# A change to a kernel

A Trainium2 kernel in raw Bass. Each change is traced through the code before it is run; then its result is given, and at the end why.

## The inputs

From the reference program:

~~~python
D_MODEL = 1024
BATCH = 1
SEQ = 512
DEPTH = 1
DEC_BATCH = 8
DEC_SEQ = 4
PAST_LEN = 4096
PAGE_SIZE = 128
MIX_WIDTH = D_MODEL
HGRN_WIDTH = MIX_WIDTH // 2
HGRN_HEADS = 4
HGRN_HEAD_DIM = HGRN_WIDTH // HGRN_HEADS
HGRN_KEY_DIM = 128
HGRN_KEY_WIDTH = HGRN_HEADS * HGRN_KEY_DIM
CONV_DIM = MIX_WIDTH - HGRN_WIDTH
CONV_GROUPS = 8
CONV_K = 3
IN_SIZES = [HGRN_KEY_WIDTH, HGRN_KEY_WIDTH, HGRN_WIDTH, HGRN_WIDTH,
            CONV_DIM, CONV_DIM, CONV_DIM]
N_IN = sum(IN_SIZES)
N_EXPERTS = 16
N_EXPERT_GROUPS = 4
EXPERTS_PER_GROUP = N_EXPERTS // N_EXPERT_GROUPS
TOP_K = 2
EXPERT_FF = 512
CHUNK = 64
ALPHA = (2 * DEPTH) ** 0.25
BETA = (8 * DEPTH) ** -0.25
LN_EPS = 1e-5
RMS_EPS = 1e-6
kernel_name = "hgrn2_shortconv_parallel_moe_decoder_step"
_drawn_inputs = setup_inputs
def setup_inputs(seed: int = 0) -> dict:
    key = jax.random.key(seed)
    ks = jax.random.split(key, 20)
    nrm = jax.random.normal
    f32 = jnp.float32
    return {
        "x_prompt": nrm(ks[0], (BATCH, SEQ, D_MODEL), f32),
        "x_sample": nrm(ks[1], (DEC_BATCH, DEC_SEQ, D_MODEL), f32),
        "state_hgrn": 0.5 * nrm(ks[2], (DEPTH, DEC_BATCH, HGRN_HEADS, HGRN_KEY_DIM, HGRN_HEAD_DIM), f32),
        "state_conv": nrm(ks[3], (DEPTH, DEC_BATCH, CONV_K - 1, CONV_DIM), f32),
        "w_in": nrm(ks[4], (DEPTH, D_MODEL, N_IN), f32) * D_MODEL ** -0.5,
        "w_out": nrm(ks[5], (DEPTH, MIX_WIDTH, D_MODEL), f32) * (MIX_WIDTH ** -0.5 * BETA),
        "lower_bounds": nrm(ks[6], (DEPTH, HGRN_KEY_WIDTH), f32),
        "hgrn_norm_g": 1.0 + 0.02 * nrm(ks[7], (DEPTH, HGRN_WIDTH), f32),
        "conv_w": nrm(ks[8], (DEPTH, CONV_K, CONV_DIM), f32) * CONV_K ** -0.5,
        "conv_norm_g": 1.0 + 0.02 * nrm(ks[9], (DEPTH, CONV_DIM), f32),
        "ln1_g": 1.0 + 0.02 * nrm(ks[10], (DEPTH, D_MODEL), f32),
        "ln1_b": 0.02 * nrm(ks[11], (DEPTH, D_MODEL), f32),
        "ln2_g": 1.0 + 0.02 * nrm(ks[12], (DEPTH, D_MODEL), f32),
        "ln2_b": 0.02 * nrm(ks[13], (DEPTH, D_MODEL), f32),
        "w_router": nrm(ks[14], (D_MODEL, N_EXPERTS), f32) * D_MODEL ** -0.5,
        "router_bias": 0.01 * nrm(ks[15], (N_EXPERTS,), f32),
        "w_gate": nrm(ks[16], (DEPTH, N_EXPERTS, D_MODEL, EXPERT_FF), f32) * D_MODEL ** -0.5,
        "w_up": nrm(ks[17], (DEPTH, N_EXPERTS, D_MODEL, EXPERT_FF), f32) * D_MODEL ** -0.5,
        "w_down": nrm(ks[18], (DEPTH, N_EXPERTS, EXPERT_FF, D_MODEL), f32) * (EXPERT_FF ** -0.5 * BETA),
    }
def setup_inputs(seed=0):
    import zlib
    import numpy as np
    out = dict(_drawn_inputs(seed))
    spreads = {}
    factors = {'ln2_g': 8.329, 'ln2_b': 7.927, 'router_bias': 3.388, 'hgrn_norm_g': 4.1}
    for name, (base, spread) in spreads.items():
        noise = np.random.default_rng([zlib.crc32(name.encode()), seed]).standard_normal(out[name].shape)
        drawn = base * np.exp(spread * noise) if base else spread * noise
        out[name] = __import__('jax').numpy.asarray(drawn.astype(out[name].dtype))
    for name, factor in factors.items():
        out[name] = (out[name] * factor).astype(out[name].dtype)
    return out
~~~

## The kernel

This version passes the check below. Parts that the changes do not touch are left out, as marked.

~~~python
from contextlib import ExitStack
import numpy as np
import concourse.bass as bass
from concourse import mybir
F32 = mybir.dt.float32
F32R = mybir.dt.float32r
U8 = mybir.dt.uint8
I32 = mybir.dt.int32
BF16 = mybir.dt.bfloat16
U32 = mybir.dt.uint32
ALU = mybir.AluOpType
ACT = mybir.ActivationFunctionType
AX = mybir.AxisListType.X
P = 128
D = 1024
KT = D // P
SEQ, DB, DS = 512, 8, 4
NS = DB * DS
T = SEQ + NS
HT = T // 2
NTT = (T + P - 1) // P
H = 4
NC = SEQ // P
LEVELS = 7
SLEVELS = 2
CW = 256
N_IN = 3584
NCH = N_IN // CW
NWO = D // CW
UW = 2 + SEQ + DB * (2 + DS)
E, TOPG, FF = 16, 4, 512
NRAW = 8
RING = 4
NOV = 8
NBLK = E + NOV
ALPHA = float(2 ** 0.25)
LN_EPS, RMS_EPS = 1e-5, 1e-6
ORDER = [("f", 2), ("f", 3), ("q", 0), ("q", 1), ("v", 4), ("v", 5), ("gc", 10), ("gc", 11),
# ... lines 39 to 46 left out
BY_DVE = ("cx", "gb")
# ... lines 48 to 57 stand in the diff
    c[:, C_ID:C_ID + P] = np.eye(P)
# ... lines 59 to 63 left out
    c[:, C_RST:C_RST + T] = np.where(t < SEQ, t % P != 0, (t - SEQ) % DS != 0)
# ... lines 65 to 70 stand in the diff
    s[:, SM_VAL:SM_VAL + NTT] = (np.arange(NTT)[None, :] * P + p[:, None]) < T
# ... lines 72 to 79 left out
def build(nc, a):
    ctx = ExitStack()
    def sem(name):
        return ctx.enter_context(nc.semaphore(name))
    with ctx:
        x1_dram = nc.dram_tensor("x1_by_token", (T, D), F32, kind="Internal").ap()
        yg_dram = nc.dram_tensor("y_by_slot", (NBLK * P, D), F32, kind="Internal").ap()
        FW = 35472
        FA = ctx.enter_context(nc.sbuf_tensor("FA", [P, FW], F32))
        RA = ctx.enter_context(nc.sbuf_tensor("RA", [P, 68 * 256], F32R))
        masks = ctx.enter_context(nc.sbuf_tensor("masks", [P, LEVELS * P], U8))
        itab = ctx.enter_context(nc.sbuf_tensor("itab", [P, 16], I32))
        ids = ctx.enter_context(nc.sbuf_tensor("ids", [P, NBLK], I32))
        slot_i = ctx.enter_context(nc.sbuf_tensor("slot_i", [P, 2 * NTT], I32))
        bank = [ctx.enter_context(nc.psum_tensor(f"bank{i}", [P, 512], F32)) for i in range(8)]
        def fa(off, n):
            return FA[:, off:off + n]
        const = fa(0, C_N)
        ident, tri = const[:, C_ID:C_ID + P], const[:, C_TRI:C_TRI + P]
        ones = const[:, C_ONE:C_ONE + P]
# ... lines 100 to 106 stand in the diff
        s0_decay = fa(o_small + 88 + H * NC, DB * H)
        rt = fa(o_small + 136, 464)
        assert o_small + 600 <= 2048
        K = 256
# ... lines 111 to 120 left out
        Z0 = Q0 + 3 * H * T
        z = heads(Z0)
        yc = heads(Z0)
        E0 = Z0 + H * T
# ... lines 125 to 128 left out
        U0 = AT0 + H * NC * P + H * NS
# ... lines 130 to 145 left out
        xr = fa(E0, NTT * D).rearrange("p (t n) -> p t n", t=NTT)
# ... lines 147 to 158 left out
        xg = [fa(56 * K, D), fa(60 * K, D)]
# ... lines 160 to 171 stand in the diff
        s_id, s_w0, s_h0, s_l0 = sem("ident_in"), sem("w0_first_half_in"), sem("hi_first_half"), sem("lo_first_half")
# ... lines 173 to 179 left out
        s_zero, s_fill = sem("zero_tile"), sem("slots_filled")
        s_abs, s_lnf, s_b = sem("abs_z"), sem("ln1p"), sem("b_ready")
        s_d, s_e, s_z, s_p, s_pc = sem("exponent"), sem("decay"), sem("decayed_qk"), sem("pairs"), sem("pairs_used")
        s_ps = sem("sample_pairs_used")
# ... lines 184 to 190 stand in the diff
        s_csq, s_cms, s_crt, s_crc, s_cbc = (sem("conv_squares"), sem("conv_mean_square"), sem("conv_root"),
                                             sem("conv_reciprocal"), sem("conv_scale_spread"))
        s_cf, s_ch, s_cl = sem("conv_row_f32"), sem("conv_row_hi"), sem("conv_row_lo")
        s_hg, s_sg = sem("o_gain_in"), sem("silu_g_scaled")
        s_qm = sem("q_masked")
        s_osq, s_red, s_ort, s_on, s_ot, s_oh_, s_ol = (sem("o_squares"), sem("o_mean_square"), sem("o_root"), sem("o_normed"),
                                                       sem("o_transposed"), sem("o_hi"), sem("o_lo"))
        s_xr, s_lnp, s_lnp2, s_wr = sem("residual_in"), sem("ln1_params_in"), sem("ln2_params_in"), sem("router_in")
        s_xr0 = sem("residual_zeroed")
        s_w, s_wc = sem("mix_out"), sem("mix_added")
# ... lines 201 to 206 left out
        m_raw = [sem(f"moe_raw_in{i}") for i in range(NRAW)]
        m_xg = [sem(f"moe_x_in{i}") for i in range(2)]
        m_t, m_th, m_tl = sem("moe_x_transposed"), sem("moe_xT_hi"), sem("moe_xT_lo")
        m_hi, m_lo, m_use = sem("moe_hi"), sem("moe_lo"), sem("moe_chunk_used")
        m_sg, m_h, m_ht, m_hh, m_hl = sem("moe_silu"), sem("moe_h"), sem("moe_h_transposed"), sem("moe_hT_hi"), sem("moe_hT_lo")
# ... lines 212 to 218 stand in the diff
# ... lines 219 to 242 left out
        def x_place(m):
            n = P if m % NTT < 4 else NS
            c0 = P if m == 2 * NTT - 1 else 0
            return bank[x_bank(m)][:, c0:c0 + 4 * n]
        def sum_banks(tt):
# ... lines 248 to 259 stand in the diff
        ra = lambda i: rt[:, 88 + i * NE:88 + (i + 1) * NE]
        t3 = lambda v: v.rearrange("p (t e) -> p t e", t=NTT)
        t4 = lambda v: v.rearrange("p (x e) -> p x e", e=TOPG)
        r_l, r_p, r_o1, r_o2 = ra(0), ra(1), ra(2), ra(3)
# ... lines 264 to 269 stand in the diff
            return bank[((7, 4, 5, 0, 3), (6, 7, 4, 5, 0))[half][tt]]
# ... lines 271 to 289 left out
        def count_of(bi, j):
            if isinstance(bi, int) and bi == 0:
                return {0: 1, 1: 2, 4: 3, 5: 4}[j]
            if isinstance(bi, int) and bi == E:
                return 6 * E - 2 + j - 1
            return 6 * bi + j - 1
# ... lines 296 to 318 left out
        def _(sp):
# ... lines 320 to 360 left out
            sp.wait_ge(s_o, NTT)
            sp.wait_ge(s_xr0, 1)
            sp.dma_start(xr[:, 0:4, :], a["x_prompt"][0].rearrange("(t p) n -> p t n", p=P)).then_inc(s_xr, 16)
# ... lines 364 to 370 stand in the diff
            sp.dma_start(a["out_hgrn_sample"][0].rearrange("b h k v -> k b h v"), s0).then_inc(s_sto, 16)
            for i, name in ((2, "ln2_g"), (3, "ln2_b")):
                sp.dma_start(ln[:, i, :], a[name].broadcast_to([P, D])).then_inc(s_lnp2, 16)
# ... lines 374 to 380 left out
            def load(n, src):
                slot, _ = raw_place(n)
# ... lines 383 to 396 stand in the diff
            load(1, source(1, 0, None))
# ... lines 398 to 400 left out
            for tt in range(NTT):
# ... lines 402 to 421 stand in the diff
                        with sp.If(v < n_over):
                            e = sp.value_load(itab[0:1, bass.ds(v + 1, 1)], min_val=0, max_val=E - 1)
                            for o, j in enumerate(OV_ORDER):
                                sp.wait_ge(m_lo, 6 * E + 6 * v + o + 1 - NRAW)
# ... lines 426 to 440 left out
        def _(pool):
# ... lines 442 to 450 stand in the diff
# ... lines 451 to 500 left out
            def store(bi, par):
                pool.wait_ge(m_ya, bi + 1)
                pool.wait_ge(m_yd, bi + 1)
                pool.dma_start(y_slot[bi], ysb[par]).then_inc(m_st[par], 16)
            def step(bi, par):
                pool.wait_ge(m_t, bi)
# ... lines 507 to 518 stand in the diff
                for v in range(NOV):
# ... lines 520 to 538 stand in the diff
            def link(ins):
                chain[0] += 1
                ins.then_inc(s_ac, 1)
                act.wait_ge(s_ac, chain[0])
# ... lines 543 to 590 left out
            for o in range(NCH + 1):
# ... lines 592 to 619 left out
                if o == NCH:
                    for g in range(2):
                        act.wait_ge(s_cms, g + 1)
                        nc.scalar.activation(r_conv[:, g * HT:(g + 1) * HT], bank[6 + g][0:8, 0:HT], ACT.Sqrt,
                                             bias=eps_rms[0:8, :], scale=1.0 / 64).then_inc(s_crt, 1)
            evacuate(NCH - 1)
# ... lines 626 to 631 stand in the diff
                rows = P if tt < 4 else NS
                act.wait_ge(s_o, i + 1)
# ... lines 634 to 644 stand in the diff
# ... lines 645 to 701 left out
            def y_half(bi, par):
                act.wait_ge(m_use, down_count(bi))
                if not (isinstance(bi, int) and bi < 2):
                    act.wait_ge(m_st[par], store_count(bi, par))
                nc.scalar.activation(ysb[par][:, 0:512], bank[5][:, :], ACT.Copy).then_inc(m_ya, 1)
            def step(bi, par, s=None, i=0):
                first, last = isinstance(bi, int) and bi == 0, isinstance(bi, int) and bi == E - 1
                after = None if s is None else s + 1
                if not first:
                    mhi(bi, 2, s, i)
                    h_hi(bi - 1)
                    mhi(bi, 3, s, i)
                if not first:
                    mhi(bi, 4, s, i)
                    silu(bi)
                mhi(bi, 5, s, i)
                if first:
                    silu(bi)
                if not last:
                    mhi(bi + 1, 0, after, i)
                if last:
                    mhi(E, 2)
                if not first:
                    y_half(bi - 1, 1 - par)
                if not last:
                    x_hi(bi + 1, 1 - par)
# ... lines 728 to 734 stand in the diff
                    step(RING * i + s, s % 2, s, i)
# ... lines 736 to 741 left out
            with act.If(0 < n_over):
                with act.Fori(0, NOV // RING) as i:
                    for r in range(RING):
                        v, par = RING * i + r, r % 2
                        with act.If(v < n_over):
                            x_hi(E + v, par)
                            for s in range(6):
# ... lines 749 to 753 left out
                                nc.scalar.activation(split[s % 3][0], raw[place], ACT.Copy).then_inc(m_hi, 1)
                                if s == 3:
                                    act.wait_ge(m_use, 6 * E + 6 * v + 2)
# ... lines 757 to 770 stand in the diff
        @block.vector
        def _(dve):
            tt_, ts_, stt = nc.vector.tensor_tensor, nc.vector.tensor_scalar, nc.vector.scalar_tensor_tensor
            chain = [0]
            def link(ins):
                chain[0] += 1
                ins.then_inc(s_dv, 1)
# ... lines 778 to 783 stand in the diff
# ... lines 784 to 900 left out
            for c in range(NC):
# ... lines 902 to 905 left out
                else:
                    dve.wait_ge(s_st, c)
                    for h in range(H):
                        last = stt(state[:, c, h, :], state[:, c - 1, h, :], p_decay[:, h, c:c + 1], pb[:, h * P:(h + 1) * P],
                                   ALU.mult, ALU.add)
# ... lines 911 to 922 stand in the diff
# ... lines 923 to 925 left out
                nc.vector.tensor_reduce(ss[0:rows, 4 * i:4 * i + 4], o_sq[i % 2][0:rows, :].rearrange("p (h v) -> p h v", h=H),
                                        AX, ALU.add).then_inc(s_red, 1)
# ... lines 928 to 943 left out
            def ln_out(tt):
# ... lines 945 to 947 left out
                stt(xr[:, tt, :], xr[:, tt, :], rt[:, tt:tt + 1], ln[:, 1, :], ALU.mult, ALU.add).then_inc(s_x1, 1)
            def add_mix(half, tt):
                rows = P if tt < 4 else NS
                n = NTT * half + tt + 1
# ... lines 952 to 958 stand in the diff
# ... lines 959 to 989 left out
            base, nb, before, over = rb(360, NE), rb(440, 32), rb(472, E), rb(504, NE)
            more = rb(664, 4 * E).rearrange("p (e j) -> p e j", e=E)
# ... lines 992 to 997 stand in the diff
# ... lines 998 to 1010 left out
            link(tt_(pv[:, :, 5:6], p4[:, :, 1:2], p4[:, :, 2:3], ALU.add))
# ... lines 1012 to 1031 stand in the diff
            link(nc.vector.reciprocal(tf[:, 8:8 + NTT], tf[:, 8:8 + NTT]))
# ... lines 1033 to 1037 left out
            link(tt_(more, cnt.unsqueeze(2).broadcast_to([P, E, 4]), full, ALU.is_gt))
# ... lines 1039 to 1046 stand in the diff
            both = rt[:, 88 + 2 * NE:88 + 4 * NE].rearrange("p (n x) -> p n x", n=2)
# ... lines 1048 to 1065 left out
            def overflow_table():
# ... lines 1067 to 1071 left out
# ... lines 1072 to 1077 stand in the diff
                tt_(sl[1], raw[n], f(sl[0]), ALU.subtract).then_inc(m_lo, 1)
            def mlo(bi, j, s=None, i=0):
                place, _ = raw_place(count_of(bi if s is None else s, j) - 1, i)
                dve.wait_ge(m_hi, count_of(bi, j))
                sl = split[split_slot(bi, j)]
                tt_(sl[1], raw[place], f(sl[0]), ALU.subtract).then_inc(m_lo, 1)
            def x_lo(bi, par):
                for c in range(2):
                    dve.wait_ge(m_th, 2 * bi + c + 1)
                    tt_(xgT[par][1][:, 4 * c:4 * c + 4, :], bank[c][:, :].rearrange("p (k t) -> p k t", k=4),
                        f(xgT[par][0][:, 4 * c:4 * c + 4, :]), ALU.subtract).then_inc(m_tl, 1)
# ... lines 1089 to 1092 left out
            def y_half(bi, par):
                dve.wait_ge(m_use, down_count(bi))
                if not (isinstance(bi, int) and bi < 2):
                    dve.wait_ge(m_st[par], store_count(bi, par))
                nc.vector.tensor_copy(ysb[par][:, 512:D], bank[6][:, :]).then_inc(m_yd, 1)
# ... lines 1098 to 1103 left out
            def step(bi, par, s=None, i=0):
                first, last = isinstance(bi, int) and bi == 0, isinstance(bi, int) and bi == E - 1
                after = None if s is None else s + 1
                if not first:
                    mlo(bi, 2, s, i)
                    h_lo(bi - 1)
                    mlo(bi, 3, s, i)
                if not first:
                    mlo(bi, 4, s, i)
                mlo(bi, 5, s, i)
                if not last:
                    mlo(bi + 1, 0, after, i)
                if last:
                    mlo(E, 2)
                if not first:
                    y_half(bi - 1, 1 - par)
                if not last:
                    x_lo(bi + 1, 1 - par)
                if first:
                    hidden(bi)
                if not last:
                    mlo(bi + 1, 1, after, i)
                if not first:
                    hidden(bi)
# ... lines 1128 to 1135 stand in the diff
            with dve.Fori(0, (E - 4) // RING) as i:
                for s in range(3, 3 + RING):
                    step(RING * i + s, s % 2, s, i)
# ... lines 1139 to 1147 stand in the diff
                        v, par = RING * i + r, r % 2
                        with dve.If(v < n_over):
                            x_lo(E + v, par)
                            for s in range(6):
# ... lines 1152 to 1154 left out
                                tt_(split[s % 3][1], raw[raw_place(6 * E + 6 * r + s)[0]], f(split[s % 3][0]), ALU.subtract).then_inc(m_lo, 1)
                                if s == 3:
                                    dve.wait_ge(m_ht, E + v)
                                    dve.wait_ge(m_use, 6 * E + 6 * v + 4)
# ... lines 1159 to 1172 stand in the diff
                sums = [bank[i][0:rows, :] for i in sum_banks(tt)]
                out = xr[0:rows, tt, :]
                dve.wait_ge(s_sum, tt + 1)
# ... lines 1176 to 1191 left out
        def _(pe):
# ... lines 1193 to 1367 left out
            def mix(half, conv, tt):
                c = 2 * half + (0 if conv else 1)
# ... lines 1370 to 1375 stand in the diff
                                  start=(conv and kt == 0 and i == 0), stop=(not conv and kt == 3 and i == 2))
                last.then_inc(s_w, 1)
            def sample_updates(h):
                pe.wait_ge(s_vm, h + 1)
                for g in range(2):
                    if h:
# ... lines 1382 to 1388 stand in the diff
# ... lines 1389 to 1391 left out
            pe.wait_ge(s_ol, 1)
# ... lines 1393 to 1499 left out
            def step(bi, par):
                first, last = isinstance(bi, int) and bi == 0, isinstance(bi, int) and bi == E - 1
                pe.wait_ge(m_tl, 2 * bi + 2)
                if not first:
                    pe.wait_ge(m_sg, bi)
                gate_up(bank[2], par, split_slot(bi, 0), 0, count_of(bi, 0))
                if not first:
                    h_turn(bi - 1)
                gate_up(bank[2], par, split_slot(bi, 1), 1, count_of(bi, 1))
                if not first:
                    down_ready(bi - 1)
                    down(2, 0, count_of(bi, 2))
                    down(0, 1, count_of(bi, 3))
                if not last:
# ... lines 1514 to 1523 stand in the diff
# ... lines 1524 to 1531 left out
            with pe.If(0 < n_over):
                with pe.Fori(0, NOV // 2) as i:
                    for par in range(2):
                        v = 2 * i + par
                        with pe.If(v < n_over):
# ... lines 1537 to 1547 left out
# ... lines 1548 to 1573 stand in the diff
# ... lines 1574 to 1589 left out
~~~

## The check

Each version is built for the chip and then run in the instruction-level simulator with its race detector on. The run must end, and the outputs must be finite and agree with the reference within bounds. A version can fail by a data race, a semaphore race, a deadlock, NaN or inf, wrong values, a read of memory that it has not written, or a refusal by the build. The simulator fills memory that was never written with NaN and refuses most reads of bytes that still belong to an earlier tile.

## Change 1, to the kernel above

~~~diff
--- before.py
+++ after.py
@@ -48,10 +48,12 @@
 FIRST_LEVEL_STEP = 5
 LAST_UNITS = [(True, 0), (True, 1), (False, 0), (False, 1), (True, 2), (False, 2), (True, 3), (False, 3), (True, 4), (False, 4)]
 C_ID, C_TRI, C_ONE, C_SEL, C_RST, C_SM = 0, 128, 256, 384, 416, 416 + T
-C_QM = C_SM + 90
+C_QM = C_SM + 96
 C_IO = C_QM + DB * NS
 C_N = C_IO + P
-SM_E16, SM_G4, SM_VAL, SM_SEQ, SM_TOK, SM_BLK = 0, 16, 20, 25, 33, 38
+SM_E16, SM_G4, SM_VAL, SM_SEQ, SM_TOK, SM_BLK, SM_POS, SM_LEFT = 0, 16, 20, 25, 33, 38, 64, 80
+def expert_at(s, i=0):
+    return 4 * (s % 4) + s // 4 + i
 def constants():
     p = np.arange(P)
     c = np.zeros((P, C_N), np.float32)
@@ -65,6 +67,9 @@
     s = c[:, C_SM:]
     s[:, SM_E16:SM_E16 + E] = E - np.arange(E)
     s[:, SM_BLK:SM_BLK + NBLK + 1] = P * np.arange(NBLK + 1)
+    for pos in range(E):
+        s[:, SM_POS + expert_at(pos)] = P * pos
+        s[:, SM_LEFT + expert_at(pos)] = E - pos
     s[:, SM_TOK:SM_TOK + NTT] = np.arange(NTT)[None, :] * P + p[:, None]
     c[:, C_IO:C_IO + P] = np.arange(P)[None, :]
     s[:, SM_G4:SM_G4 + TOPG] = TOPG - np.arange(TOPG)
@@ -100,7 +105,7 @@
         groups = const[:, C_SEL:C_SEL + 32].rearrange("p (j g) -> p j g", j=4)
         reset = const[:, C_RST:C_RST + T]
         groups_t = const[0:8, C_RST:C_RST + 4 * P].rearrange("p (j c) -> p j c", j=4)
-        small = const[:, C_SM:C_SM + 90]
+        small = const[:, C_SM:C_SM + 96]
         o_small = C_N
         params = fa(o_small, 88)
         p_decay = fa(o_small + 88, H * NC).rearrange("p (h c) -> p h c", h=H)
@@ -160,12 +165,17 @@
         wr = fa(Z0, KT * E).rearrange("p (k e) -> p k e", k=KT)
         silu_g, hbuf = fa(64 * K, 512), fa(66 * K, 512)
         ysb = [fa(U0, D), fa(U0 + D, D)]
-        diag = fa(Z0, (1 + 2 * NTT) * P).rearrange("p (i r) -> p i r", i=1 + 2 * NTT)
+        y_a01 = fa(Z0, 2 * D).rearrange("p (t n) -> p t n", t=2)
+        G0 = E0 + NTT * D
+        g_tok = fa(G0, NTT * P).rearrange("p (t r) -> p t r", t=NTT)
+        g_last = fa(G0 + NTT * P, T)
+        assert G0 + NTT * P + T <= U0
         y_a, y_b = fa(8 * K, NTT * D).rearrange("p (t n) -> p t n", t=NTT), \
             fa(28 * K, NTT * D).rearrange("p (t n) -> p t n", t=NTT)
         split = [[RA[:, (8 * (2 * s + w)) * K:(8 * (2 * s + w) + 8) * K] for w in range(2)] for s in range(3)]
         xT = [RA[:, 32 * K + w * KT * T:32 * K + (w + 1) * KT * T].rearrange("p (k t) -> p k t", k=KT)
               for w in range(2)]
+        x_tail = RA[:, 66 * K:68 * K].rearrange("p (k t) -> p k t", k=KT)
         xgT = [[RA[:, (48 + 8 * par + 4 * w) * K:(52 + 8 * par + 4 * w) * K].rearrange("p (k t) -> p k t", k=KT)
                 for w in range(2)] for par in range(2)]
         hT = [RA[:, (64 + 2 * w) * K:(66 + 2 * w) * K].rearrange("p (k t) -> p k t", k=4) for w in range(2)]
@@ -184,7 +194,7 @@
         s_qx, s_kx = sem("q_decayed"), sem("k_decayed")
         s_cb, s_cbt, s_cbo, s_cbs = sem("conv_tail"), sem("conv_tail_t"), sem("conv_tail_out"), sem("conv_state_stored")
         s_kt, s_ktc = sem("k_transposed"), sem("k_token_major")
-        s_su, s_st, s_o, s_oc = sem("state_update"), sem("state_ready"), sem("o_made"), sem("o_copied")
+        s_su, s_st, s_o = sem("state_update"), sem("state_ready"), sem("o_made")
         s_vm, s_sus, s_s0n, s_sto = sem("v_masked"), sem("sample_update"), sem("sample_state"), sem("sample_states_stored")
         s_stp = sem("prompt_state_stored")
         s_selt, s_sel = sem("groups_transposed"), sem("groups_t_ready")
@@ -212,7 +222,12 @@
         m_ya, m_yd = sem("moe_y_act"), sem("moe_y_dve")
         m_st = [sem(f"moe_y_stored{i}") for i in range(2)]
         s_ga = [[sem(f"rows_gathered{i}_{n}") for n in range(2)] for i in range(NTT)]
-        s_diag, s_sum, s_fvar, s_fstd, s_fg = (sem("gate_diagonals"), sem("final_sum"), sem("final_var"), sem("final_std"),
+        s_st14 = sem("moe_y_of_block_14_stored")
+        s_sort, s_gtt, s_gc = sem("slots_in_order"), sem("last_gates_transposed"), sem("last_gates_copied")
+        s_scaled = sem("term_scaled_by_pool")
+        s_bs = sem("second_term_scaled")
+        s_xa, s_xbd, s_xbp = sem("first_term_added"), sem("second_term_by_dve"), sem("second_term_by_pool")
+        s_sum, s_fvar, s_fstd, s_fg = (sem("final_sum"), sem("final_var"), sem("final_std"),
                                                sem("final_scaled"))
         s_fr, s_fs, s_yp, s_y1, s_out = (sem("final_reciprocal"), sem("final_normed"), sem("final_out_by_pool"),
                                          sem("final_out_by_dve"), sem("out_stored"))
@@ -248,12 +263,18 @@
             return ((0, 1), (2, 3), (4, 7), (5, 6), (0, 1))[tt]
         def chunk_weights(s, w):
             return split[s][w].rearrange("p (k n) -> p k n", k=KT)
+        def rows_of(tt):
+            return P if tt < 4 else NS
+        def y_of(tt, n):
+            if n == 0:
+                return y_a01[:, tt, :] if tt < 2 else y_a[0:rows_of(tt), tt - 2, :]
+            return y_b[0:rows_of(tt), tt, :]
         def tok(tt):
             return slice(tt * P, min((tt + 1) * P, T))
         NP_LEVELS = (LEVELS + 1) * H
         OV_ORDER = (0, 1, 4, 5, 2, 3)
         mv1 = rt[:, 8:8 + 2 * NTT].rearrange("p (t s) -> p t s", s=2)
-        eps_rms, eps_ln = rt[:, 20:21], rt[:, 21:22]
+        eps_rms, eps_ln, eps_out = rt[:, 20:21], rt[:, 21:22], rt[:, 22:23]
         shift = rt[:, 128:128 + NTT]
         stats = rt[:, 24:24 + 12 * NTT].rearrange("p (t s) -> p t s", t=NTT)
         NE = NTT * E
@@ -264,6 +285,7 @@
         R0 = Z0 + KT * E
         rb = lambda i, n: fa(R0 + i, n)
         gw = rt[:, 408:418]
+        gs_lo, gs_hi = rt[:, 418:423], rt[:, 423:428]
         def o_bank(tt):
             return bank[6] if tt == NTT - 1 else bank[tt]
         def w_bank(half, tt):
@@ -364,7 +386,7 @@
             sp.dma_start(xr[0:NS, 4, :], a["x_sample"].rearrange("b t n -> (b t) n")).then_inc(s_xr, 16)
             for i, name in enumerate(("ln1_g", "ln1_b")):
                 sp.dma_start(ln[:, i, :], a[name].broadcast_to([P, D])).then_inc(s_lnp, 16)
-            sp.wait_ge(s_cl, 4)
+            sp.wait_ge(s_cl, 5)
             sp.dma_start(wr, a["w_router"].rearrange("(k p) e -> p k e", p=P)).then_inc(s_wr, 16)
             sp.dma_start(rt[:, 448:464], a["router_bias"].unsqueeze(0).broadcast_to([P, E])).then_inc(s_wr, 16)
             sp.wait_ge(s_s0n, 2 * H)
@@ -383,14 +405,14 @@
                 sp.dma_start(raw[slot], src).then_inc(m_raw[slot], 16)
             def source(j, e, ep):
                 return gu_src(0, e, j) if j < 2 else d_src(ep, j - 2) if j < 4 else gu_src(1, e, j - 4)
-            def moe_loads(bi, s, chunks=range(6)):
+            def moe_loads(bi, s, chunks=range(6), i=0):
                 for j in chunks:
                     sp.wait_ge(m_lo, count_of(bi, j) - NRAW)
-                    load(count_of(s, j) - 1, source(j, bi, bi - 1))
+                    load(count_of(s, j) - 1, source(j, expert_at(s, i), expert_at(s - 1, i)))
             sp.wait_ge(s_sto, 16)
             load(3, source(5, 0, None))
-            load(4, source(0, 1, 0))
-            load(5, source(1, 1, 0))
+            load(4, source(0, expert_at(1), 0))
+            load(5, source(1, expert_at(1), 0))
             sp.wait_ge(s_lo, NCH + NWO - 2)
             load(0, source(0, 0, None))
             sp.wait_ge(s_lo, NCH + NWO - 1)
@@ -402,20 +424,28 @@
                 sp.wait_ge(s_x1, tt + 1)
                 rows = P if tt < 4 else NS
                 sp.dma_start(x1_dram[tt * P:tt * P + rows, :], xr[0:rows, tt, :]).then_inc(s_x1s, 16)
-            load(6, source(2, 1, 0))
+            load(6, source(2, expert_at(1), 0))
             moe_loads(1, 1, (4, 5))
             moe_loads(2, 2, (0,))
             sp.wait_ge(m_t, 1)
-            load(7, source(3, 1, 0))
+            load(7, source(3, expert_at(1), 0))
             moe_loads(2, 2, range(1, 6))
             with sp.Fori(0, (E - 4) // RING) as i:
                 for s in range(3, 3 + RING):
-                    moe_loads(RING * i + s, s)
+                    moe_loads(RING * i + s, s, i=i)
             moe_loads(E - 1, E - 1)
             moe_loads(E, E, (2, 3))
+            for tt in range(NTT):
+                sp.wait_ge(s_ga[tt][0], 16)
+            sp.wait_ge(m_ya, E - 1)
+            sp.wait_ge(m_yd, E - 1)
+            sp.dma_start(yg_dram.rearrange("(b p) n -> b p n", p=P)[E - 2], ysb[0]).then_inc(s_st14, 16)
             sp.wait_ge(s_slot, 3)
             n_over = sp.value_load(itab[0:1, 0:1], min_val=0, max_val=NOV)
             with sp.If(0 < n_over):
+                sp.wait_ge(s_xa, NTT)
+                for tt in range(NTT):
+                    sp.wait_ge(s_ga[tt][1], 16)
                 with sp.Fori(0, NOV // RING) as i:
                     for r in range(RING):
                         v = RING * i + r
@@ -442,9 +472,9 @@
             nc.gpsimd.memset(fa(32 * K, D), 0.0).then_inc(s_zero, 1)
             pool.wait_ge(s_zero, 1)
             pool.wait_ge(s_xl, 2 * NTT)
-            fill_src = fa(32 * K, D).unsqueeze(1).broadcast_to([P, NOV, D])
+            fill_src = fa(32 * K, D).unsqueeze(1).broadcast_to([P, NOV + 3, D])
             pool.wait_ge(s_lo, 2)
-            pool.dma_start(yg_dram[E * P:NBLK * P, :].rearrange("(b p) n -> p b n", p=P), fill_src).then_inc(s_fill, 16)
+            pool.dma_start(yg_dram[(E - 3) * P:NBLK * P, :].rearrange("(b p) n -> p b n", p=P), fill_src).then_inc(s_fill, 16)
             def exponents(l):
                 L, n = 1 << l, T if l < SLEVELS else SEQ
                 if l >= 2:
@@ -507,12 +537,36 @@
                 if bi < E - 1:
                     gather(bi + 1, 1 - par)
                 store(bi - 2, par)
-            for bi in range(2, E):
+            def gather_rows(tt, n):
+                pool.indirect_dma_start(
+                    out=y_of(tt, n), out_offset=None, in_=yg_dram,
+                    in_offset=bass.IndirectOffsetOnAxis(ap=slot_i[0:rows_of(tt), 5 * n + tt:5 * n + tt + 1].bitcast(U32), axis=0)).then_inc(s_ga[tt][n], 16)
+            def add_first(tt, again):
+                pool.wait_ge(s_ga[tt][0], 32 if again else 16)
+                rows = rows_of(tt)
+                nc.gpsimd.tensor_scalar(y_of(tt, 0), y_of(tt, 0), gs_lo[0:rows, tt:tt + 1], None, ALU.mult).then_inc(s_scaled, 1)
+                pool.wait_ge(s_scaled, (NTT if again else 0) + tt + 1)
+                nc.gpsimd.tensor_tensor(y_of(tt, 0), y_of(tt, 0), xr[0:rows, tt, :], ALU.add).then_inc(s_xa, 1)
+            for bi in range(2, E - 1):
                 step(bi, bi % 2)
-            store(E - 2, 0)
-            store(E - 1, 1)
-            for par in range(2):
-                pool.wait_ge(m_st[par], 16 * (E // 2))
+            pool.wait_ge(s_sort, 1)
+            pool.wait_ge(m_st[0], 16 * (E // 2 - 1))
+            pool.wait_ge(m_st[1], 16 * (E // 2 - 2))
+            for tt in range(2):
+                gather_rows(tt, 0)
+            for tt in range(2):
+                add_first(tt, False)
+            step(E - 1, 1)
+            pool.wait_ge(m_st[1], 16 * (E // 2 - 1))
+            for tt in range(2, NTT):
+                pool.wait_ge(m_lo, 6 * E - NRAW + tt // 2)
+                gather_rows(tt, 0)
+            for tt in range(2, NTT):
+                add_first(tt, False)
+            pool.wait_ge(s_st14, 16)
+            pool.wait_ge(m_lo, 6 * E - NRAW + 5)
+            for tt in range(NTT):
+                gather_rows(tt, 1)
             pool.wait_ge(s_slot, 3)
             n_over = pool.value_load(itab[0:1, 0:1], min_val=0, max_val=NOV)
             with pool.If(0 < n_over):
@@ -520,19 +574,24 @@
                     with pool.If(v < n_over):
                         pool.wait_ge(m_t, E + v)
                         gather(E + v, v % 2)
-                        store(E + v, v % 2)
-                        pool.wait_ge(m_st[v % 2], 16 * (E // 2) + 16 * (v // 2 + 1))
-            for tt in range(NTT):
-                rows = NS if tt == NTT - 1 else P
-                for n, dst in enumerate((y_a, y_b)):
-                    pool.indirect_dma_start(
-                        out=dst[0:rows, tt, :], out_offset=None, in_=yg_dram,
-                        in_offset=bass.IndirectOffsetOnAxis(ap=slot_i[0:rows, 5 * n + tt:5 * n + tt + 1].bitcast(U32), axis=0)).then_inc(s_ga[tt][n], 16)
+                        store(E + v, 0)
+                        pool.wait_ge(m_st[0], 16 * (E // 2 + v))
+                pool.wait_ge(s_xa, NTT)
+                for tt in range(NTT):
+                    pool.wait_ge(s_ga[tt][1], 16)
+                for tt in range(NTT):
+                    gather_rows(tt, 0)
+                    gather_rows(tt, 1)
+                for tt in range(NTT):
+                    add_first(tt, True)
+                for tt in range(NTT):
+                    pool.wait_ge(s_ga[tt][1], 32)
+            for tt in range(2, NTT):
+                pool.wait_ge(s_bs, tt - 1)
+                nc.gpsimd.tensor_tensor(y_of(tt, 1), y_of(tt, 1), y_of(tt, 0), ALU.add).then_inc(s_xbp, 1)
             for tt in range(NTT - 1):
                 pool.wait_ge(s_fs, tt + 1)
                 nc.gpsimd.tensor_tensor(xr[:, tt, :], xr[:, tt, :], ln[:, 3, :], ALU.add).then_inc(s_yp, 1)
-            for par in range(2):
-                pool.wait_ge(m_st[par], 16 * (E // 2))
         @block.scalar
         def _(act):
             chain = [0]
@@ -626,6 +685,7 @@
             for j in range(4):
                 act.wait_ge(s_cf, 2 * j + 2)
                 nc.scalar.activation(xT[0][:, 4 + j, :], yc[:, j, :], ACT.Copy).then_inc(s_ch, 1)
+            nc.scalar.activation(x_tail[:, 4:8, 0:NS], yc[:, :, SEQ:T], ACT.Copy).then_inc(s_ch, 1)
             hi(NCH + 1)
             def o_squares(i):
                 tt = i
@@ -634,11 +694,13 @@
                 if i >= 2:
                     act.wait_ge(s_red, i - 1)
                 nc.scalar.activation(o_sq[i % 2][0:rows, :], o_bank(tt)[0:rows, :], ACT.Square).then_inc(s_osq, 1)
+            def o_place(i, w):
+                return xT[w][:, 0:4, tok(i)] if i < 4 else x_tail[:, 0:4, NS * w:NS * w + NS]
             def o_hi(i):
                 tt = i
                 rows = P if tt < 4 else NS
                 act.wait_ge(s_ot, i + 1)
-                nc.scalar.activation(xT[0][:, 0:4, tok(tt)], o_bank(tt)[:, 0:4 * rows].rearrange("p (h t) -> p h t", h=H),
+                nc.scalar.activation(o_place(i, 0), o_bank(tt)[:, 0:4 * rows].rearrange("p (h t) -> p h t", h=H),
                                      ACT.Copy).then_inc(s_oh_, 1)
             o_squares(0)
             for i in range(NTT):
@@ -728,7 +790,11 @@
                     mhi(bi + 1, 1, after, i)
             x_hi(0, 0)
             step(0, 0)
+            act.wait_ge(s_gtt, 1)
+            nc.scalar.activation(g_last[:, 0:SEQ], bank[7][:, :], ACT.Copy).then_inc(s_gc, 1)
             step(1, 1)
+            act.wait_ge(s_gtt, 2)
+            nc.scalar.activation(g_last[:, SEQ:T], bank[7][:, 0:NS], ACT.Copy).then_inc(s_gc, 1)
             step(2, 0)
             with act.Fori(0, (E - 4) // RING) as i:
                 for s in range(3, 3 + RING):
@@ -757,14 +823,20 @@
                                     act.wait_ge(m_h, E + v)
                                     nc.scalar.activation(silu_g, bank[2][:, :], ACT.Silu).then_inc(m_sg, 1)
                             act.wait_ge(m_use, 6 * E + 6 * v + 6)
-                            act.wait_ge(m_st[par], 16 * (E // 2 + r // 2) + 8 * RING * i)
-                            nc.scalar.activation(ysb[par][:, 0:512], bank[5][:, :], ACT.Copy).then_inc(m_ya, 1)
+                            act.wait_ge(s_st14, 16)
+                            act.wait_ge(m_st[0], 16 * (E // 2 - 1 + r) + 16 * RING * i)
+                            nc.scalar.activation(ysb[0][:, 0:512], bank[5][:, :], ACT.Copy).then_inc(m_ya, 1)
+                for tt in range(2, NTT):
+                    act.wait_ge(s_ga[tt][1], 32)
             nc.scalar.activation(shift[:, 0:1], eps_ln, ACT.Sqrt)
+            for tt in range(2, NTT):
+                act.wait_ge(s_ga[tt][1], 16)
+                nc.scalar.activation(y_of(tt, 1), y_of(tt, 1), ACT.Copy, scale=gs_hi[0:rows_of(tt), tt:tt + 1]).then_inc(s_bs, 1)
             for tt in range(NTT):
                 rows = P if tt < 4 else NS
                 act.wait_ge(s_fvar, tt + 1)
                 nc.scalar.activation(rt[0:rows, tt:tt + 1], mv1[0:rows, tt, 1:2], ACT.Sqrt,
-                                     bias=eps_ln[0:rows, :]).then_inc(s_fstd, 1)
+                                     bias=eps_out[0:rows, :]).then_inc(s_fstd, 1)
                 if tt < NTT - 1:
                     act.wait_ge(s_fr, tt + 1)
                     nc.scalar.activation(xr[:, tt, :], xr[:, tt, :], ACT.Copy, scale=rt[:, tt:tt + 1]).then_inc(s_fs, 1)
@@ -778,6 +850,7 @@
                 dve.wait_ge(s_dv, chain[0])
             f = lambda r: r.bitcast(F32)
             nc.vector.memset(eps_rms, RMS_EPS)
+            nc.vector.memset(eps_out, LN_EPS / ALPHA ** 2)
             link(nc.vector.memset(eps_ln, LN_EPS))
             def x_lo_front(hf):
                 for tt in range(NTT):
@@ -911,12 +984,16 @@
                     last.then_inc(s_st, 1)
                 dve.wait_ge(s_ch, c + 1)
                 tt_(xT[1][:, 4 + c, :], yc[:, c, :], f(xT[0][:, 4 + c, :]), ALU.subtract).then_inc(s_cl, 1)
+            dve.wait_ge(s_ch, 5)
+            tt_(x_tail[:, 4:8, NS:2 * NS], yc[:, :, SEQ:T], f(x_tail[:, 4:8, 0:NS]), ALU.subtract).then_inc(s_cl, 1)
+            def o_place(i, w):
+                return xT[w][:, 0:4, tok(i)] if i < 4 else x_tail[:, 0:4, NS * w:NS * w + NS]
             def o_lo(i):
                 tt = i
                 rows = P if tt < 4 else NS
                 dve.wait_ge(s_oh_, i + 1)
-                tt_(xT[1][:, 0:4, tok(tt)], o_bank(tt)[:, 0:4 * rows].rearrange("p (h t) -> p h t", h=H),
-                    f(xT[0][:, 0:4, tok(tt)]), ALU.subtract).then_inc(s_ol, 1)
+                tt_(o_place(i, 1), o_bank(tt)[:, 0:4 * rows].rearrange("p (h t) -> p h t", h=H),
+                    f(o_place(i, 0)), ALU.subtract).then_inc(s_ol, 1)
             dve.wait_ge(s_sg, 2)
             for i, tt in enumerate(range(NTT)):
                 rows = P if tt < 4 else NS
@@ -952,7 +1029,11 @@
                 cols = slice(512 * half, 512 * half + 512)
                 dve.wait_ge(s_w, mix_unit(half, False, tt))
                 dst = xr[0:rows, tt, cols]
-                stt(dst, dst, ALPHA, w_bank(half, tt)[0:rows, :], ALU.mult, ALU.add).then_inc(s_wc, 1)
+                if tt < NTT - 1:
+                    stt(dst, dst, ALPHA, w_bank(half, tt)[0:rows, :], ALU.mult, ALU.add).then_inc(s_wc, 1)
+                else:
+                    link(stt(dst, dst, ALPHA, w_bank(half, tt)[0:NS, :], ALU.mult, ALU.add))
+                    tt_(dst, dst, w_bank(half, tt)[NS:2 * NS, :], ALU.add).then_inc(s_wc, 1)
                 dve.wait_ge(s_wc, n)
                 nc.vector.bn_stats(stats[:, tt, 6 * half:6 * half + 6], xr[:, tt, cols]).then_inc(s_dv, 1)
                 chain[0] += 1
@@ -992,6 +1073,7 @@
             rank, tmp = rb(264, NE), rb(728, E)
             prod = fa(B0 + 1024, 2 * NE)
             slot_f, tf, blk = rb(584, 2 * NTT), rb(600, 16), rb(616, 2 * NTT)
+            top1, top2, swap, sort_a, sort_b = rb(632, NTT), rb(640, NTT), rb(648, NTT), rb(744, 2 * NTT), rb(760, 2 * NTT)
             bc = lambda v, n: v.unsqueeze(2).broadcast_to([P, v.shape[1], n])
             dve.wait_ge(s_wr, 32)
             nc.vector.memset(nb[:, 0:1], 0.0)
@@ -1012,20 +1094,20 @@
             g3 = lambda v: v.rearrange("p (t g) -> p t g", t=NTT)
             link(nc.vector.tensor_reduce(gs, pv, AX, ALU.max))
             link(nc.vector.tensor_reduce(gm, g3(gs), AX, ALU.max))
-            def first_max(out, vals, mxv, order, n):
+            def first_max(out, vals, mxv, order, n, top):
                 link(tt_(out, vals, bc(mxv, n), ALU.is_equal))
                 link(tt_(out, out, order.unsqueeze(1).broadcast_to([P, NTT, n]), ALU.mult))
-                link(nc.vector.tensor_reduce(tf[:, 0:NTT], out, AX, ALU.max))
-                link(tt_(out, out, bc(tf[:, 0:NTT], n), ALU.is_equal))
-            first_max(g3(g1), g3(gs), gm, small[:, SM_G4:SM_G4 + TOPG], TOPG)
+                link(nc.vector.tensor_reduce(top, out, AX, ALU.max))
+                link(tt_(out, out, bc(top, n), ALU.is_equal))
+            first_max(g3(g1), g3(gs), gm, small[:, SM_G4:SM_G4 + TOPG], TOPG, tf[:, 0:NTT])
             gmask = g1.unsqueeze(2).broadcast_to([P, NTT * TOPG, TOPG])
             eo = small[:, SM_E16:SM_E16 + E]
             link(tt_(t4(pm), p4, gmask, ALU.mult))
             link(nc.vector.tensor_reduce(m1, t3(pm), AX, ALU.max))
-            first_max(t3(r_o1), t3(pm), m1, eo, E)
+            first_max(t3(r_o1), t3(pm), m1, eo, E, top1)
             link(stt(pm, r_o1, -4.0, pm, ALU.mult, ALU.add))
             link(nc.vector.tensor_reduce(m2, t3(pm), AX, ALU.max))
-            first_max(t3(r_o2), t3(pm), m2, eo, E)
+            first_max(t3(r_o2), t3(pm), m2, eo, E, top2)
             tt_(choice[:, 0:4 * E], r_o1[:, 0:4 * E], r_o2[:, 0:4 * E], ALU.add)
             tt_(choice[0:NS, 4 * E:NE], r_o1[0:NS, 4 * E:NE], r_o2[0:NS, 4 * E:NE], ALU.add).then_inc(s_oh, 1)
             link(tt_(tf[:, 8:8 + NTT], m1, m2, ALU.add))
@@ -1039,8 +1121,8 @@
             link(nc.vector.tensor_reduce(nb[:, 1:1 + E], more, AX, ALU.add))
             link(nc.vector.tensor_tensor_scan(before, ones[:, 0:E], nb[:, 0:E], 0.0, ALU.mult, ALU.add))
             tt_(t3(base), in_tile.rearrange("p (t e) -> p t e", t=NTT),
-                small[:, SM_BLK:SM_BLK + E].unsqueeze(1).broadcast_to([P, NTT, E]), ALU.add)
-            link(stt(tmp, before, -1.0, eo, ALU.add, ALU.add))
+                small[:, SM_POS:SM_POS + E].unsqueeze(1).broadcast_to([P, NTT, E]), ALU.add)
+            link(stt(tmp, before, -1.0, small[:, SM_LEFT:SM_LEFT + E], ALU.add, ALU.add))
             link(stt(t3(over), in_tile.rearrange("p (t e) -> p t e", t=NTT), float(P),
                      tmp.unsqueeze(1).broadcast_to([P, NTT, E]), ALU.is_ge, ALU.mult))
             link(stt(rank, over, float(P), base, ALU.mult, ALU.add))
@@ -1072,6 +1154,23 @@
                 link(ts_(tf[:, 1:1 + NOV], tf[:, 1:1 + NOV], float(E - 1), None, ALU.min))
                 nc.vector.tensor_copy(itab[:, 0:1 + NOV], tf[:, 0:1 + NOV]).then_inc(s_slot, 3)
                 dve.wait_ge(s_slot, 3)
+            def order_slots():
+                link(tt_(swap, top1, top2, ALU.is_lt))
+                swap2 = swap.unsqueeze(1).broadcast_to([P, 2, NTT])
+                pairs_of = lambda v: v.rearrange("p (n t) -> p n t", n=2)
+                for vals, lo_, hi_, scale in ((gw, gs_lo, gs_hi, 1.0 / ALPHA), (slot_f, slot_i[:, 0:NTT], blk[:, 0:NTT], 1.0)):
+                    link(tt_(pairs_of(sort_a), pairs_of(vals), swap2, ALU.mult))
+                    link(tt_(sort_b, vals, sort_a, ALU.subtract))
+                    link(tt_(sort_b[:, 0:NTT], sort_b[:, 0:NTT], sort_a[:, NTT:2 * NTT], ALU.add))
+                    link(tt_(sort_b[:, NTT:2 * NTT], sort_b[:, NTT:2 * NTT], sort_a[:, 0:NTT], ALU.add))
+                    ts_(lo_, sort_b[:, 0:NTT], scale, None, ALU.mult)
+                    link(ts_(hi_, sort_b[:, NTT:2 * NTT], scale, None, ALU.mult))
+                nc.vector.tensor_copy(slot_i[:, NTT:2 * NTT], blk[:, 0:NTT]).then_inc(s_sort, 1)
+                link(ts_(blk[:, NTT:2 * NTT], blk[:, 0:NTT], float((E - 1) * P), None, ALU.subtract))
+                for tt in range(NTT):
+                    last = ts_(g_tok[:, tt, :], const[:, C_IO:C_IO + P], blk[:, NTT + tt:NTT + tt + 1], gs_hi[:, tt:tt + 1],
+                               ALU.is_equal, ALU.mult)
+                last.then_inc(s_sort, 1)
             def first_lo(n):
                 dve.wait_ge(m_hi, n + 1)
                 sl = split[split_slot(0, (0, 1, 4)[n])]
@@ -1128,8 +1227,9 @@
             first_lo(0)
             first_lo(1)
             first_lo(2)
+            x_lo(0, 0)
             overflow_table()
-            x_lo(0, 0)
+            order_slots()
             step(0, 0)
             step(1, 1)
             step(2, 0)
@@ -1139,9 +1239,9 @@
             step(E - 1, 1)
             h_lo(E - 1)
             mlo(E, 3)
-            y_half(E - 1, 1)
             dve.wait_ge(s_slot, 3)
             n_over = dve.value_load(itab[0:1, 0:1], min_val=0, max_val=NOV)
+            y_half(E - 1, 1)
             with dve.If(0 < n_over):
                 with dve.Fori(0, NOV // RING) as i:
                     for r in range(RING):
@@ -1159,14 +1259,16 @@
                                     dve.wait_ge(m_sg, E + v + 1)
                                     tt_(hbuf, silu_g, bank[3][:, :], ALU.mult).then_inc(m_h, 1)
                             dve.wait_ge(m_use, 6 * E + 6 * v + 6)
-                            dve.wait_ge(m_st[par], 16 * (E // 2 + r // 2) + 8 * RING * i)
-                            nc.vector.tensor_copy(ysb[par][:, 512:D], bank[6][:, :]).then_inc(m_yd, 1)
-            ts_(diag[:, 0, :], ident, ALPHA, None, ALU.mult).then_inc(s_diag, 1)
-            for tt in range(NTT):
-                rows = P if tt < 4 else NS
-                for n in range(2):
-                    ts_(diag[0:rows, 1 + 2 * tt + n, 0:rows], ident[0:rows, 0:rows],
-                        gw[0:rows, n * NTT + tt:n * NTT + tt + 1], None, ALU.mult).then_inc(s_diag, 1)
+                            dve.wait_ge(s_st14, 16)
+                            dve.wait_ge(m_st[0], 16 * (E // 2 - 1 + r) + 16 * RING * i)
+                            nc.vector.tensor_copy(ysb[0][:, 512:D], bank[6][:, :]).then_inc(m_yd, 1)
+                for tt in range(2):
+                    dve.wait_ge(s_ga[tt][1], 32)
+                dve.wait_ge(s_xa, 2 * NTT)
+            for tt in range(2):
+                dve.wait_ge(s_ga[tt][1], 16)
+                dve.wait_ge(s_xa, tt + 1)
+                stt(y_of(tt, 1), y_of(tt, 1), gs_hi[:, tt:tt + 1], y_of(tt, 0), ALU.mult, ALU.add).then_inc(s_xbd, 1)
             dve.wait_ge(s_lnp2, 32)
             for tt in range(NTT):
                 rows = P if tt < 4 else NS
@@ -1370,6 +1472,17 @@
                 pe.wait_ge(s_lo, NCH + c + 1)
                 wh, wl = [split[(NCH + c) % 2][w].rearrange("p (k n) -> p k n", k=4) for w in range(2)]
                 rows, k0 = P if tt < 4 else NS, 4 if conv else 0
+                if tt == NTT - 1:
+                    to = w_bank(half, tt)
+                    for kt in range(4):
+                        first, end = conv and kt == 0, not conv and kt == 3
+                        if not end:
+                            mm(to[0:2 * NS, :], x_tail[:, k0 + kt, :], wh[:, kt, :], start=first, stop=False)
+                        last = mm(to[0:NS, :], x_tail[:, k0 + kt, 0:NS], wl[:, kt, :], start=False, stop=False)
+                        if end:
+                            last = mm(to[0:2 * NS, :], x_tail[:, k0 + kt, :], wh[:, kt, :], start=False, stop=True)
+                    last.then_inc(s_w, 1)
+                    return
                 for kt in range(4):
                     for i, (x_, w_) in enumerate(((0, wh), (0, wl), (1, wh))):
                         last = mm(w_bank(half, tt)[0:rows, :], xT[x_][:, k0 + kt, tok(tt)], w_[:, kt, :],
@@ -1382,7 +1495,7 @@
                         pe.wait_ge(s_s0n, 2 * h + g - 1)
                     mm(bank[1 + g][:, :], k_tok_s[0:NS, h, :], v_msk[0:NS, 4 * g:4 * g + 4, :],
                        start=True, stop=True).then_inc(s_sus, 1)
-            pe.wait_ge(s_cl, 4)
+            pe.wait_ge(s_cl, 5)
             pe.wait_ge(s_st, NC)
             mix(0, True, 0)
             turn_o(3)
@@ -1514,10 +1627,19 @@
                     x_turn(bi + 1, 1 - par)
                 gate_up(bank[3], par, split_slot(bi, 4), 0, count_of(bi, 4))
                 gate_up(bank[3], par, split_slot(bi, 5), 1, count_of(bi, 5))
+            def turn_gates(tiles):
+                for tt in tiles:
+                    rows, c0 = P if tt < 4 else NS, (tt % 4) * P
+                    last = tr(bank[7][:, c0:c0 + rows], g_tok[0:rows, tt, :], ident[0:rows, 0:rows])
+                last.then_inc(s_gtt, 1)
             keep_clock(28)
             x_turn(0, 0)
             step(0, 0)
+            pe.wait_ge(s_sort, 2)
+            turn_gates(range(4))
             step(1, 1)
+            pe.wait_ge(s_gc, 1)
+            turn_gates((4,))
             step(2, 0)
             with pe.Fori(0, (E - 4) // 2) as i:
                 step(2 * i + 3, 1)
@@ -1548,26 +1670,22 @@
                             down(2, 1, base + 6)
                             pe.wait_ge(m_ya, E + v + 1)
                             pe.wait_ge(m_yd, E + v + 1)
-            def weigh(tt, d, src, first, last):
-                rows = P if tt < 4 else NS
-                for g, i in enumerate(sum_banks(tt)):
-                    ins = mm(bank[i][0:rows, :], diag[0:rows, d, 0:rows], src[0:rows, tt, 512 * g:512 * g + 512],
-                             start=first, stop=last)
-                return ins
-            pe.wait_ge(s_diag, 1)
-            for tt in range(3):
-                weigh(tt, 0, xr, True, False)
+            pe.wait_ge(s_gc, 2)
             pe.wait_ge(m_ya, E)
             pe.wait_ge(m_yd, E)
-            weigh(3, 0, xr, True, False)
-            pe.wait_ge(s_diag, 1 + 2 * NTT)
             for tt in range(NTT):
+                rows = P if tt < 4 else NS
                 if tt == 4:
                     pe.wait_ge(s_fg, 1)
-                    weigh(4, 0, xr, True, False)
-                for n, y in enumerate((y_a, y_b)):
-                    pe.wait_ge(s_ga[tt][n], 16)
-                    last = weigh(tt, 1 + 2 * tt + n, y, False, n == 1)
+                for g, i in enumerate(sum_banks(tt)):
+                    mm(bank[i][0:rows, :], g_last[:, tok(tt)], ysb[1][:, 512 * g:512 * g + 512], start=True, stop=False)
+                if tt < 2:
+                    pe.wait_ge(s_xbd, tt + 1)
+                else:
+                    pe.wait_ge(s_xbp, tt - 1)
+                for g, i in enumerate(sum_banks(tt)):
+                    last = mm(bank[i][0:rows, :], ident[0:rows, 0:rows], y_of(tt, 1)[:, 512 * g:512 * g + 512],
+                              start=False, stop=True)
                 last.then_inc(s_sum, 1)
 _INS = ["x_prompt", "x_sample", "state_hgrn", "state_conv", "w_in", "w_out", "hgrn_norm_g", "conv_w", "conv_norm_g",
         "ln1_g", "ln1_b", "ln2_g", "ln2_b", "w_router", "router_bias", "w_gate", "w_up", "w_down"]
~~~

### Trace

1. The hunks, in order.
- Constants: `C_QM` +6 columns, `SM_POS`, `SM_LEFT`, `expert_at`; `small` is 96 wide.
- FA: `diag` replaced by `y_a01` (Z0, 2048), `g_tok`, `g_last` at G0. RA: `x_tail` at 66K:68K.
- Semaphores: `s_oc`, `s_diag` removed; ten added.
- Helpers `y_of`, `rows_of`; `eps_out` rt 22, `gs_lo/hi` rt 418:428.
- SP: `s_cl` 5, permuted expert loads, block 14 stored on `s_st14`, new overflow waits.
- Pool: fill from block 13, early gathers, `add_first`, adds on `s_xbp`; final `m_st` waits removed.
- ACT: `x_tail` copy, `o_place`, `g_last` copies from bank 7, overflow to `ysb[0]`, scaling on `s_bs`.
- DVE: `x_tail` low half, split `add_mix`, `top1/top2`, `order_slots`, `s_xbd`.
- PE: tail `mix`, `turn_gates` into bank 7, new final sums.

2. Constants. `SM_BLK` spans 38..62, `SM_POS` 64..79, `SM_LEFT` 80..95; they fit 96. C_N = 960+96+256+128 = 1440, +600 = 2040 ≤ 2048. G0 needs 640+544 = 1184 words below U0; the E0-to-U0 layout lines are left out, so the assert cannot be summed.

3. Permutation. In the loop s = 3..6 at position 4i+s: s=3 gives 12+i, and `expert_at(4i+3)` = 12+i; s=4 gives 1+i = `expert_at(4i+4)`. For s−1=2: 8+i, matching position 4i+2. Position 15 is expert 15, and `expert_at(15)` feeds the last down loads. Overflow slot: 128·pos + count + 128·(before−1+16−pos) = 128·(15+before)+count, as before.

4. Do early gathers read blocks already stored? The top two lie in one group of four consecutive experts, and `swap` puts the lower index first (`eo` is larger for lower index). The lower expert has e%4 ≤ 2; its position is 4·(e%4)+e//4 ≤ 11. Pool stores: steps 2..14 store blocks 0..12. `m_st[0] >= 112` covers even blocks 0..12, `m_st[1] >= 96` odd blocks 1..11. All first-term blocks have landed, or are zero-filled overflow blocks.

5. Do they collide with a store in flight? The indirect source is all of `yg_dram`. At the first gathers all 13 stores are complete. `add_first` waits `s_ga[0..1][0]` before `step(15)` stores block 13. `m_st[1] >= 112` precedes gathers tt=2..4. SP stores block 14 only after all five `s_ga[tt][0] >= 16`, and Pool waits `s_st14` before second-term gathers. Blocks 13..23 are filled with zero; block 15 is never stored, so its gathered rows add zero and `g_last` supplies them. The `s_fill` wait is in left-out lines.

6. `y_a01` at Z0 against router scratch. `rb` starts at Z0+128 and `order_slots` uses `blk` at rb 616, `sort_b` at rb 760, all inside Z0..Z0+2047. Pool waits only `s_sort >= 1`; after that increment DVE still runs `ts_(blk[:, NTT:2*NTT], ...)` and the five `g_tok` instructions reading `blk`. Is the gather ordered after them? Pool also waits `m_st[0] >= 112`, which needs `m_yd >= 13`, incremented by much later DVE instructions, and `step` waited `m_t`, behind PE's `s_sort >= 2`. The chain through `s_sort >= 2` closes it.

7. Inside `order_slots`. Unlinked `ts_(lo_, ...)` is followed by a linked one, whose wait covers the queue before `sort_b` is rewritten. `tensor_copy(slot_i[:, NTT:], blk[:, 0:NTT])` follows the link on `blk`. Writing `slot_i` after earlier readers: `overflow_table` waits `s_slot`; whether PE or Pool reads `slot_i` before that is in left-out lines. `top1/top2` at rb 632/640 clear `blk` (616..625). `s_sort` steps 1 then 2 from one engine, in order.

8. Bank 7. PE waits `s_sort >= 2`, transposes four tiles, ACT copies at `s_gtt >= 1`, PE waits `s_gc >= 1`, writes [128, 32], ACT copies, and the final sums wait `s_gc >= 2`. DVE reaches `order_slots` after `x_lo(0,0)`, then `step(0,0)` supplies PE's `m_lo`. ACT's `step(0,0)` ends with `x_hi(1)` and `mhi(1,1)`, both fed by PE's step 0 progress; PE's `s_sort` wait needs nothing from ACT's `step(0,0)`. No cycle forms. The earlier user of bank 7 is `w_bank`, long consumed.

9. `ysb` reuse. ACT `y_half(14)` waits `m_st[0]` for block 12, `y_half(15)` waits `m_st[1]` for block 13; `store_count` is left out, but both stores exist on those semaphores. Overflow v waits `s_st14` and 16·(7+v); Pool's store v brings `m_st[0]` to 16·(8+v). The counts agree.

10. `y_a`, `y_b` over raw slots. FA 8K onwards presumably aliases `raw`; the defining lines are left out. Waits: tt=2,3 at `m_lo >= 89`, tt=4 at 90, `y_b` at 93, of 96. Chunks counted 89..96 are the last use of each slot, and count 88+k+1 frees slot k under order by count. `y_a` tt−2 = 0,1 spans 8K..16K (one 2048-word slot), freed at 89; tt=4 starts the next, freed at 90; `y_b` spans 28K..48K, slots 2.5 to 5, freed by 93. The arithmetic fits slot 0 at 8K. `m_lo` 93 and 94 are `mlo(15,5)` and `mlo(16,2)`, needing nothing from Pool past `step(15)`.

11. Overflow path. SP waits `s_xa >= 5` and `s_ga[tt][1] >= 16` before reloading raw, which then overwrites `y_a`, `y_b`; Pool regathers both and recomputes `add_first` from unmodified `xr`. ACT waits 32 for tt 2..4, DVE waits 32 and `s_xa >= 10`. Regathers follow the last overflow store, hence the last `m_lo`. DVE's `s_xa >= tt+1` outside the branch is then already met.

12. Final terms. `s_bs >= tt−1` matches ACT's increments 1..3; PE's `s_xbp >= tt−1` and `s_xbd >= tt+1` match. Pool's in-place pair has the `s_scaled` wait; later adds touch the same partitions per core, and `add_first`'s last write is separated from the `s_xbp` add by no explicit `s_xa` wait on the plain path. The add reads `y_of(tt,0)`, written by Pool on the same partitions, with waits and five gathers between. A strict detector may still count this as unordered; the Trainium skill's warning covers only partitions another Q7 core wrote. The risk stays open but modest. Scaling by 1/ALPHA with eps/ALPHA² leaves the norm unchanged.

13. `x_tail`. RA 66K:68K is [8, 64], inside `xT[1]`'s range? `xT` spans 32K to 32K+8704 = 66K exactly, so no overlap; `hT[1]` reuses it much later. ACT's fifth `s_ch` copy follows the wait `s_cf >= 8`; DVE waits `s_ch >= 5`; PE waits `s_cl >= 5`. The matmul writes 64 partitions with `start` first, covering two quadrants; rows 0:32 get hi·wh+hi·wl, rows 32:64 lo·wh. DVE adds PSUM partitions 32:64 to SBUF 0:32; the start-partition refusal in the Trainium skill's "VectorE: DVE Perf Modes" compares SBUF inputs only. `mix(0, True, 4)` reads only columns k 4:8, both halves written.

14. Operands. Pool touches no PSUM. Final matmuls are fp32 from FA; `y_of(tt,1)` for tt=4 has 32 rows against `ident[0:32,0:32]`. Empty slots of `ysb[1]` meet zero gates and must be finite, as gathered `x1` rows are. PE waits `m_ya`, `m_yd >= 16` before banks 5, 6.

15. Weighing. No printed count fails on any schedule. The riskiest new access is the early gather into `y_a01` over router scratch and beside stores to `yg_dram`, closed by `pool.wait_ge(m_st[0], 16 * (E // 2 - 1))` and SP's `s_ga[tt][0]` waits. The leftover risk is the Pool read in step 12, which would show as a data race. The forecast is a pass, with moderate confidence.

Verdict before the run: it passes the check (chance of passing: 62 in 100).

### Result

The version failed with a data race.

~~~text
RaceCondition: Single-core race (core 0)
READ(FA) without proper synchronization with prior op WRITE(FA) which is Pool instruction #81, but this READ is only synchronized with Pool instructions through #80.
Prior Instruction I-823 :  PL TensorTensor wait:S[term_scaled_by_pool]>=5 out=[dt.float32@FA_set+4096:[[35472, 32], [1, 1024]]] in=[dt.float32@FA_set+4096:[[35472, 32], [1, 1024]], dt.float32@FA_set+30208:[[35472, 32], [1, 1024]]] op=AluOpType.add  update:S[first_term_added]++1
Current Instruction I-1017 :  PL TensorTensor wait:S[second_term_scaled]>=3 out=[dt.float32@FA_set+11264:[[35472, 32], [1, 1024]]] in=[dt.float32@FA_set+11264:[[35472, 32], [1, 1024]], dt.float32@FA_set+4096:[[35472, 32], [1, 1024]]] op=AluOpType.add  update:S[second_term_by_pool]++1
~~~

## Trying a fix

Step 12 left this open. Pool #81 is `add_first(4)`'s add, writing FA+4096, `y_of(4, 0)`, with an update of `s_xa`; I-1017 is the tt = 4 add, which waits only on `s_bs`. A repair needs Pool waits on `s_xa`, for both passes of `add_first`.

~~~diff
--- before.py
+++ after.py
@@ -587,4 +587,6 @@
                 for tt in range(NTT):
                     pool.wait_ge(s_ga[tt][1], 32)
+                pool.wait_ge(s_xa, 2 * NTT)
+            pool.wait_ge(s_xa, NTT)
             for tt in range(2, NTT):
                 pool.wait_ge(s_bs, tt - 1)
~~~

On the plain path Pool makes five increments of `s_xa` before the new wait for 5, so the wait is met and covers #81. With overflow there are ten, all before the wait for 10. Both waits count only earlier Pool work, so no deadlock can arise from them. The reported add is near the end of the program, which leaves little code after it, but a fault in the final sums or wrong values may still have been hidden. Chance of passing: 80 in 100.

The patched version passed the check.

The run confirms that the plain path's wait closes the reported race; the patched version was not run on a chip. It is a cure. The wait before the loop also orders the tt = 2 and tt = 3 adds after the last add of `add_first(4)`, which only the tt = 4 add needs: `add_first(4)` itself waits for `s_scaled` at 5, which already covers the adds of tiles 2 and 3. The wait for `2 * NTT` stands in a branch that the failing run skipped, since the branch's own wait for `NTT` would have covered #81. The passing run on the same inputs therefore does not test it.

## Why change 1 failed

The rule is that a Pool read of what Pool wrote, with no drain between, needs a semaphore chain that covers that write, even in one queue. It comes from the race detector's message. The waits for `NTT` that the change did add, in Pool and SP, stand inside `If(0 < n_over)`. Before the change no Pool compute instruction touched the gathered rows: PE read them after `s_ga` and summed them in PSUM.

Harm on a chip is not settled (not run). The Trainium skill's "GPSIMD Engine Reference" reports stale reads where a different Q7 core wrote the partitions; here both instructions start at partition 0 and cover the same 32, so each core reads what it wrote itself, and the checker asks for more than that warning does.

The trace in hindsight. Step 12 reached the exact pair: "`add_first`'s last write is separated from the `s_xbp` add by no explicit `s_xa` wait on the plain path". It then called the risk "open but modest", leaning on same partitions and "waits and five gathers between", and step 15 ranked it below a pass. The assumption left unchecked was that those waits order the write. Listing them shows that none does: `s_st14`, `m_lo`, `s_slot` and `s_bs` have no chain that passes through the fifth increment of `s_xa`, and issuing a DMA proves no completion of earlier compute. The printed code also showed the convention: `add_first` itself waits `s_scaled` between two Pool instructions on the same partitions. A missing wait on every schedule with `n_over` zero should have set the forecast at a data race.

Steps 11 and 12 also missed that the overflow path has the same gap after `add_first(4, True)`, which the patched version closes with its wait for `2 * NTT`. The counts of steps 3, 4 and 9 recount correctly. Step 1's "ten added" is wrong: the diff adds nine semaphores. Step 10 is off by one: by `count_of`, `m_lo` 93 and 94 are `mlo(15,4)` and `mlo(15,5)`, and `mlo(16,2)` is 95. Neither slip bears on the race.

To carry over. When a Pool compute instruction reads what an earlier one wrote, with no drain between, check that a wait before the reader chains back to the write, or to a later Pool compute instruction, on every path, the path that skips the `If` included, and at the count of the last round; waits on other engines and DMA issues in between do not count unless they make such a chain.
